# A change to a kernel

A Trainium2 kernel in Tile. Each change is traced through the code before it is run; then its result is given, and at the end why.

## The inputs

From the reference program:

~~~python
D_MODEL = 1024
BATCH = 1
SEQ = 1024
DEPTH = 2
GRID_W = 64
CTX_LEN = 256
CHUNK = 128
WINDOW = 128
HEAD_DIM = 64
N_GROUPS = 4
GROUP_WIDTH = D_MODEL // N_GROUPS
MIX_WIDTH = N_GROUPS * GROUP_WIDTH
N_HEADS = GROUP_WIDTH // HEAD_DIM
N_KV_HEADS = N_HEADS // 2
KV_WIDTH = N_KV_HEADS * HEAD_DIM
IN_SPLITS = (2 * GROUP_WIDTH, GROUP_WIDTH,
             GROUP_WIDTH, GROUP_WIDTH, GROUP_WIDTH, GROUP_WIDTH,
             GROUP_WIDTH, KV_WIDTH, KV_WIDTH, GROUP_WIDTH,
             GROUP_WIDTH, KV_WIDTH, KV_WIDTH, GROUP_WIDTH)
IN_WIDTH = 11 * GROUP_WIDTH + 4 * KV_WIDTH
ROPE_BASE = 10000.0
RMS_EPS = 1e-6
ATTN_SCALE = HEAD_DIM ** -0.5
NEG_INF = -1e30
kernel_name = 'hybrid_parallel_group_flow_block'
_drawn_inputs = setup_inputs
def setup_inputs(seed: int = 0) -> dict:
    key = jax.random.key(seed)
    ks = jax.random.split(key, 20)
    f32 = jnp.float32
    nrm = lambda k, shape, s: jax.random.normal(k, shape, f32) * s
    base_rate = jnp.asarray(np.log(-np.log(1.0 - 2.0 ** (-5.0 - np.arange(N_HEADS)))), f32)
    return {
        'x': nrm(ks[0], (BATCH, SEQ, D_MODEL), 1.0),
        'c': nrm(ks[1], (BATCH, D_MODEL), 1.0),
        'ctx': nrm(ks[2], (BATCH, CTX_LEN, D_MODEL), 1.0),
        'c_ctx': nrm(ks[3], (D_MODEL,), 1.0),
        'norm_gain': 1.0 + nrm(ks[4], (DEPTH, D_MODEL), 0.02),
        'w_mod': nrm(ks[5], (DEPTH, D_MODEL, 3 * D_MODEL), 0.5 * D_MODEL ** -0.5),
        'b_mod': nrm(ks[6], (DEPTH, 3 * D_MODEL), 0.01),
        'w_in': nrm(ks[7], (DEPTH, D_MODEL, IN_WIDTH), D_MODEL ** -0.5),
        'w_out': nrm(ks[8], (DEPTH, MIX_WIDTH, D_MODEL), MIX_WIDTH ** -0.5),
        'mlp_mix': nrm(ks[9], (DEPTH, N_HEADS, CHUNK, CHUNK), CHUNK ** -0.5),
        'mlp_bias': 1.0 + nrm(ks[10], (DEPTH, N_HEADS, CHUNK), 0.1),
        'ret_decay_fwd': base_rate + nrm(ks[11], (DEPTH, N_HEADS), 0.05),
        'ret_decay_bwd': base_rate + nrm(ks[12], (DEPTH, N_HEADS), 0.05),
        'ret_norm': 1.0 + nrm(ks[13], (DEPTH, N_HEADS, HEAD_DIM), 0.02),
        'attn_q_norm': 1.0 + nrm(ks[14], (DEPTH, HEAD_DIM), 0.02),
        'attn_k_norm': 1.0 + nrm(ks[15], (DEPTH, HEAD_DIM), 0.02),
        'swa_q_norm': 1.0 + nrm(ks[16], (DEPTH, HEAD_DIM), 0.02),
        'swa_k_norm': 1.0 + nrm(ks[17], (DEPTH, HEAD_DIM), 0.02),
        'swa_sink': nrm(ks[18], (DEPTH, N_HEADS), 0.5),
    }
def setup_inputs(seed=0):
    import zlib
    import numpy as np
    out = dict(_drawn_inputs(seed))
    spreads = {}
    factors = {'norm_gain': 8.0,
     'b_mod': 5.959,
     'mlp_bias': 5.8,
     'ret_norm': 52.703,
     'attn_q_norm': 8.0,
     'attn_k_norm': 8.0,
     'swa_q_norm': 8.0,
     'swa_k_norm': 8.0,
     'swa_sink': 8.0}
    for name, (base, spread) in spreads.items():
        noise = np.random.default_rng([zlib.crc32(name.encode()), seed]).standard_normal(out[name].shape)
        drawn = base * np.exp(spread * noise) if base else spread * noise
        out[name] = jnp.asarray(drawn.astype(out[name].dtype))
    for name, factor in factors.items():
        out[name] = (out[name] * factor).astype(out[name].dtype)
    return out
~~~

## The kernel

This version passes the check below. Parts that the changes do not touch are left out, as marked.

~~~python
import heapq
from collections import deque
from contextlib import ExitStack
import numpy as np
import concourse.bacc as bacc
import concourse.bass as bass
import concourse.tile as tile
from concourse import mybir
from concourse.bass_utils import run_bass_kernel_spmd
F32 = mybir.dt.float32
F32R = mybir.dt.float32r
BF16 = mybir.dt.bfloat16
F16 = mybir.dt.float16
AF = mybir.ActivationFunctionType
ALU = mybir.AluOpType
AX = mybir.AxisListType
DEPTH = 2
# ... lines 18 to 24 stand in the diff
MASKS = [None, None, 0, None, 1]
PLAN = ("W0", "W1", "X0", "X1", "B1", "N1", "F1", "X2", "B0", "N0", "W2", "N2", "F0", "Z1", "Z2", "R0", "W3", "Z0", "M01", "B2", "S0",
        "M02", "X3", "W4", "M00", "F2", "N3", "R1", "B3", "P01", "F3", "R3", "Z3", "M11", "P02", "W5", "X4", "S1", "P00", "M10", "B4", "M12", "R2",
        "M03", "M13", "P11", "F4", "B5", "N4", "P03", "S2", "W6", "P12", "W7", "P10", "L", "F5", "Z4", "M20", "M22", "P13", "M04", "M21", "B6",
        "B7", "M24", "M23", "S3", "F6", "M14", "P21", "F7", "M32", "K", "P22", "M30", "M31", "M34", "P20", "P23", "P04", "P30", "P31", "P14", "P32",
        "M33", "P24", "P33", "P34")
GAP = 2
CHAIN = (1, 1, 1, 1)
PM = 6
TERMS = ((0, 0), (0, 1), (1, 0))
CHUNKS = ((0, 4), (4, 4), (8, 2))
P_SCALE = 16384.0
P_LOG = float(np.log(P_SCALE))
QK_SCALE = 4096.0
GELU_C = 0.7978845608028654
# ... lines 40 to 46 stand in the diff
    for p in range(2):
        a, b = r(128 * p, 128 * p + 128), r(64 * p, 64 * p + 64)
        cols[f"C{p}"] = np.concatenate([1792 + a, 2048 + b, 2176 + b])
        cols[f"D{p}"] = np.concatenate([2560 + a, 2816 + b, 2944 + b])
        cols[f"ua{p}"] = np.concatenate([a, 512 + a])
        cols[f"Bb{p}"] = np.concatenate([768 + a, 1536 + a])
    return cols
def _constants():
    f = np.float32
    p = np.arange(128)
    parts = {}
    parts["ident"] = np.eye(128, dtype=f)
    sel = np.zeros((128, 2), f)
    sel[[0, 32, 64, 96], 0] = 1.0
    sel[[1, 33, 65, 97], 1] = 1.0
    parts["sel"] = sel
    parts["colj"] = np.stack([127 - p, p], axis=1).astype(f)
    t = np.arange(1024)
    inv = (f(1.0) / (f(10000.0) ** (np.arange(0, 32, 2, dtype=f) / f(32)))).astype(f)
    ar = (t // 64).astype(f)[:, None] * inv[None, :]
    ac = (t % 64).astype(f)[:, None] * inv[None, :]
    ang = np.concatenate([ar, ar, ac, ac], axis=-1).astype(f)
    sign = np.where((np.arange(64) % 32) < 16, -1.0, 1.0)
    for name, a in (("cos", np.cos(ang.astype(np.float64))), ("sin", np.sin(ang.astype(np.float64)) * sign)):
        a = a.astype(f).reshape(8, 128, 64)
        parts[name] = np.concatenate([a[:, :, :32].transpose(1, 0, 2).reshape(128, 256), a[0, :, 32:]], axis=1)
    d = p[None, :] - p[:, None]
    parts["da"] = np.maximum(d, 0).astype(f)
    parts["db"] = np.maximum(-d, 0).astype(f)
    parts["rf"] = np.broadcast_to(p[None, :] + 1, (128, 128)).astype(f)
    parts["rb"] = np.broadcast_to(128 - p[None, :], (128, 128)).astype(f)
    mask = np.zeros((128, 5, 128), f)
    i, j = p[:, None], p[None, :]
    mask[:, 2] = np.where(j >= i, 0.0, -1e30)
    mask[:, 4] = np.where(j <= i, 0.0, -1e30)
    parts["mask"] = mask.reshape(128, 640)
    where, n = {}, 0
    for k, a in parts.items():
        where[k] = (n, n + a.shape[1])
        n += a.shape[1]
    return np.concatenate(list(parts.values()), axis=1).astype(f), where
def build(nc, tc, A, dbg=None):
    with ExitStack() as es, tc.manual_schedule():
        Program(nc, tc, A, es, dbg or {}).run()
class Program:
    def __init__(self, nc, tc, A, es, dbg):
        self.tc, self.A = tc, A
        self.V, self.S, self.G, self.T, self.SP = dbg.get("engines", (nc.vector, nc.scalar, nc.gpsimd, nc.tensor, nc.sync))
        pool = lambda n, **k: es.enter_context(tc.tile_pool(name=n, bufs=1, **k))
        self.cp, self.wp, self.gp = pool("const"), pool("w"), pool("gen")
        self.dp = pool("scratch", space=bass.MemoryType.DRAM)
        self.pp = pool("ps", space=bass.MemoryType.PSUM)
        self.uid = 0
        self.n = self.seq = self.next = 0
        self.due, self.jobs = [], deque()
        self.lc = [None] * DEPTH
        self.mods = [{} for _ in range(DEPTH)]
        self.ready = [-1] * NT
# ... lines 105 to 117 left out
    def tile(self, pool, shape, dt, tag, n, bufs=1):
        return pool.tile(list(shape), dt, tag=tag, name=self.nm(n), bufs=bufs)
    def ga(self, shape=(128, 512), dt=F32, n="ga"):
        return self.tile(self.gp, shape, dt, "ga", n, BUFS["ga"])
    def gv(self, shape=(128, 512), dt=F32, n="gv"):
        return self.tile(self.gp, shape, dt, "gv", n, BUFS["gv"])
    def gg(self, shape=(128, 512), dt=F32, n="gg"):
        return self.tile(self.gp, shape, dt, "gg", n, BUFS["gg"])
    def gd(self, shape=(128, 512), dt=F32, n="gd"):
        return self.tile(self.gp, shape, dt, "gd", n, BUFS["gd"])
    def sm(self, e, n="sm"):
        return self.tile(self.gp, (128, 8 if e == "g" else 16), F32, "sm" + e, n, BUFS["sm"])
    def pj(self, n="pj"):
        return self.tile(self.pp, (128, 512), F32, "pj", n, 2)
    def pm(self, n="pm", hold=1):
        for i in range(hold + 1):
            self.banks[self.n + i] = self.banks.get(self.n + i, 0) + 1
        return self.tile(self.pp, (128, 512), F32, "pm", n, PM)
    def later(self, d, fn):
        self.seq += 1
        heapq.heappush(self.due, (self.n + d, self.seq, fn))
# ... lines 139 to 145 left out
    def hook(self):
        self.n += 1
        while self.due and self.due[0][0] <= self.n:
            heapq.heappop(self.due)[2]()
        self.lows = [x for x in self.lows if x > self.n + CHAIN[0]]
        if self.jobs and self.n >= self.next and self.banks.get(self.n, 0) + 3 <= PM and len(self.lows) < 2:
            self.lows.append(self.n + sum(CHAIN))
            fn, gap = self.jobs.popleft()
            fn()
            self.next = max(self.next, self.n - 2) + gap
    def drain(self):
        while self.due or self.jobs:
            self.hook()
    def load_raw(self, g, q):
        if g < len(self.groups):
            r = self.raws[g, q] = self.tile(self.wp, (128, 512), F32, "raw", "raw", 4)
# ... lines 162 to 170 left out
    def next_group(self, mod=None):
# ... lines 172 to 175 left out
        if mod is not None:
            box = {}
            self.later(5, lambda: self.mod_load(mod, box))
            def products():
                self.mod_products(mod, box["raw"], box)
# ... lines 181 to 193 left out
    def unit_a(self, W, pair, last=False, layer=None, tiles=(0, 1)):
        ps = self.pj("ua")
        tail = self.tail() if last else {}
        steps = [(i, k) for k in range(KT) for i in tiles] if last else [(i, k) for i in tiles for k in range(KT)]
        for j, (i, k) in enumerate(steps):
            if j % 4 == 0:
                self.hook()
# ... lines 201 to 207 left out
    def unit_b(self, W, b, ch, last=False):
        t0, n = CHUNKS[ch]
        ps = self.pj("ub")
        tail = self.tail() if last else {}
        for k in range(KT):
            if k % (2 if n == 4 else 4) == 0:
                self.hook()
# ... lines 215 to 220 left out
    def constants(self):
# ... lines 222 to 243 left out
        self.HT = cp.tile([128, NT, KT, 2, 128], F32R, name="HT")
        dp = self.dp
        self.x1 = dp.tile([NL, 128, 1024], F32, name="x1")
        self.mxd = [dp.tile([NT, 128, KT, 128], F32, name=f"mxd{l}") for l in range(DEPTH)]
        self.gated = [dp.tile([2, 1024], F32, name=f"gate{l}") for l in range(DEPTH)]
        self.sgd = [dp.tile([2, 2, 128, NT * 128], F32, name=f"silu{l}") for l in range(DEPTH)]
        self.svd = [dp.tile([2, 128, NT * 128], F32, name=f"svt{l}") for l in range(DEPTH)]
    def more_constants(self):
        cw, c = self.cw, self.A["consts"]
        self.SP.dma_start(out=self.cst[:, self.first:], in_=c[:, self.first:self.small])
        for o, w in ((0, 512), (512, 128)):
            mf = self.gd(n="mf")
# ... lines 256 to 264 left out
    def mod_load(self, mod, box):
        l, n = mod
        box["raw"] = []
        for q in range(4):
            r = self.tile(self.wp, (128, 512), F32, "raw", "raw", 4)
            self.SP.dma_start(out=r.rearrange("p (a b) -> p a b", a=2), in_=self.A["wmod"][l, n][:, 2 * q:2 * q + 2, :])
            box["raw"].append(r)
        if n >= 8:
            o = 256 * (n - 8)
            box["gb"] = self.gd(n="gb")
            self.SP.dma_start(out=box["gb"][0:2, 0:256], in_=self.A["bmodgate"][l][:, o:o + 256])
    def mod_products(self, mod, raw, box):
        ps = box["ps"] = self.pm("mod")
        for h in range(2):
            for q in range(4):
                self.T.matmul(ps[32 * q:32 * q + 32, 0:256], self.cond[:, 2 * q + h, :], raw[q][:, 256 * h:256 * h + 256],
                              start=(h == 0), stop=(h == 1))
    def mod_evac(self, mod, box):
        box["ms"] = self.ga(n="ms")
        self.S.activation(box["ms"][:, 0:256], box["ps"][:, 0:256], AF.Copy)
    def mod_finish(self, mod, box):
# ... lines 286 to 288 left out
        if n < 8:
# ... lines 290 to 295 left out
            else:
                t = self.sm("v", "mt")
# ... lines 298 to 301 left out
        else:
            self.T.matmul(pc[0:2, 0:256], self.sel, ms[:, 0:256], start=True, stop=True)
            gb = box["gb"]
            box["go"] = self.gv(n="go")
# ... lines 306 to 311 left out
    def rstd(self, ss, n, inv):
        t, r = self.sm("g", "rt"), self.sm("g", "rr")
# ... lines 314 to 316 left out
    def evac(self, ps, n=512):
        o = self.ga(n="ev")
# ... lines 319 to 323 left out
    def norm_pair(self, l, pair, xr, steps, ss, x):
        V, S, G = self.V, self.S, self.G
        m, c = self.mods[l], (0 if pair < 4 else 1)
        st = self.sm("v", "nss")
        V.reduce_sum(st[:, 0:2], ss.rearrange("p (n i) -> p i n", i=2), axis=AX.X)
        r = self.rstd(st[:, 0:2], 2, 1.0 / 1024)
# ... lines 330 to 339 left out
        def shift(q, pt):
            k0 = 2 * q
            hf = self.ga(n="hf")
# ... lines 343 to 349 left out
            V.tensor_copy(hi, hv)
            self.e("hlow").tensor_sub(lo, hv, hi.bitcast(F32))
            if q == 3:
                self.ready[2 * pair] = self.ready[2 * pair + 1] = l
        for q in range(4):
            self.later(steps[0] + q * steps[3], lambda q=q: part(q))
    def layer_consts(self, l):
        A, V, S, SP, cp = self.A, self.V, self.S, self.SP, self.cp
        lc = self.lc[l] = {}
        t = lambda shape, n, tag=None: self.tile(cp, shape, F32, tag or n, n)
        mr = self.gd(n="mixr")
        SP.dma_start(out=mr.rearrange("p (h j) -> p h j", h=4), in_=A["mix"][l].rearrange("h i j -> i h j"))
        lt = t((128, 410), "lconst")
        SP.dma_start(out=lt[:, 0:406], in_=A["lconst"][l])
        gains = {"C": lt[:, 0:192], "D": lt[:, 192:384]}
        mb, rn, lg, lq, sk = (lt[:, i:j] for i, j in ((384, 388), (388, 390), (390, 398), (398, 402), (402, 410)))
        lc["gain"], lc["c"] = gains, {}
        lc["sink"], lc["nsink"], lc["mbias"], lc["rn"] = sk[:, 0:4], sk[:, 4:8], mb, rn
        self.later(3 if l else 1, lambda: self.layer_tables(l, gains, rn, lg, lq, sk, mr))
    def layer_tables(self, l, gains, rn, lg, lq, sk, mr):
        V, S, cp, lc = self.V, self.S, self.cp, self.lc[l]
        t = lambda shape, n, tag=None: self.tile(cp, shape, F32, tag or n, n)
        for typ in "CD":
            gn, mx = gains[typ], t((128, 8), f"gmx{typ}")
            g3 = gn.rearrange("p (h d) -> p h d", d=64)
            V.tensor_reduce(mx[:, 0:3], g3, axis=AX.X, op=ALU.max, apply_absolute_value=True)
            V.tensor_scalar(mx[:, 0:3], mx[:, 0:3], 1.0 / QK_SCALE, 1e-30, ALU.mult, ALU.max)
            V.reciprocal(mx[:, 3:6], mx[:, 0:3])
            V.tensor_mul(g3, g3, mx[:, 3:6].unsqueeze(2).to_broadcast([128, 3, 64]))
            V.tensor_scalar(mx[:, 6:7], mx[:, 1:2], mx[:, 2:3], 0.125, ALU.mult, ALU.mult)
            V.tensor_scalar(mx[:, 7:8], mx[:, 6:7], -1.0, None, ALU.mult)
            lc["c"][typ] = (mx[:, 6:7], mx[:, 7:8])
        V.tensor_scalar(sk[:, 4:8], sk[:, 0:4], -1.0, None, ALU.mult)
        V.tensor_scalar(rn, rn, 0.5, None, ALU.mult)
        mt = lc["mixT"] = t((128, 4, 128), "mixT")
        kd = t((128, 2, 4), "kd")
        S.activation(lg, lg, AF.Exp)
        S.activation(lq, lq, AF.Exp)
        V.tensor_scalar(lg, lg, -1.0, None, ALU.mult)
        V.tensor_scalar(lq, lq, -1.0, None, ALU.mult)
        cd = t((128, 4), "cd")
        S.activation(cd, lq, AF.Exp, scale=128.0)
        for fb in range(2):
            V.tensor_scalar(kd[:, fb, :], lg[:, 4 * fb:4 * fb + 4], self.colj[:, fb:fb + 1], None, ALU.mult)
        S.activation(kd, kd, AF.Exp)
        lc["kd"], lc["cd"], lc["lg"], lc["lq"] = kd, cd, lg, lq
        def mix():
            pt = self.pm("mixp")
            self.turn(pt, mr, 4, "mix")
            V.tensor_copy(mt.rearrange("p h j -> p (h j)"), pt)
        self.later(7, mix)
    def decay_tables(self, l):
        V, S, lc = self.V, self.S, self.lc[l]
# ... lines 403 to 409 stand in the diff
            for h in range(4):
                tb = self.gv(n="tb")
                V.tensor_scalar(tb[:, :128], db, lg[:, 4 + h:5 + h], None, ALU.mult)
                V.scalar_tensor_tensor(dec[:, h, :], da, lg[:, h:h + 1], tb[:, :128], ALU.mult, ALU.add)
            self.later(3, exps)
        def exps():
            S.activation(dec, dec, AF.Exp)
            for p in range(2):
                for fb in range(2):
                    S.activation(qd[:, p, fb, :], rf if fb == 0 else rb, AF.Exp, scale=lq[:, 2 * p + fb:2 * p + fb + 1])
        self.later(3, products)
    def nchunks(self):
        return 2 if self.last else 3
    def order(self):
        return (0, 1) if self.last else (2, 0, 1)
    def branches(self, l):
        self.l, self.last = l, l == DEPTH - 1
        st = {}
        for gi, g in enumerate(GROUPS):
            mod = None
            if l == 0 and 1 <= gi <= 12:
                mod = (0, 7 + gi) if gi < 5 else (1, gi - 5)
            elif l == 1 and 1 <= gi < 5:
                mod = (1, 7 + gi)
            start = l == 0 and gi == 0
            W = None if start else self.next_group(mod)
            if l == 1 and gi == 0:
                self.later(3, lambda: self.layer_consts(l))
            if l == 0 and gi == 4:
                self.later(8, lambda: self.mod_setup(1))
            p = int(g[-1]) if g[-1].isdigit() else 0
            if g[0] in "CD":
                self.qkv_group(W, g[0], p, start)
            elif g in ("gg", "sg"):
                self.gate_group(W, 0 if g == "gg" else 1)
            elif g == "v":
                self.v_group(W)
# ... lines 447 to 457 stand in the diff
        self.finish_branches()
# ... lines 459 to 465 stand in the diff
            kvT = self.evac(ps, 256)
            self.when_bank(2, lambda: back(kvT))
        def back(kvT):
            pt = self.pm("kvx")
            self.turn(pt, kvT, 2, "kvx")
            self.later(1, lambda: first(4, pt, 1))
        def first(pair, ps, nh=3):
            w = 64 * nh
            raw = self.evac(ps, 2 * w + 128)[:, :2 * w + 128].rearrange("p (t c) -> p t c", t=2)
            sq = self.ga((128, 2, w), n="sq")
            S.activation(sq, raw[:, :, 0:w], AF.Square)
            S.activation(vf[:, 2 * pair:2 * pair + 2, :], raw[:, :, w:w + 64], AF.Copy)
            self.later(1, lambda: second(pair, raw, sq, nh))
        def second(pair, raw, sq, nh):
# ... lines 480 to 486 stand in the diff
            V.tensor_mul(qn.rearrange("p t (h d) -> p t h d", d=64), raw[:, :, 0:w].rearrange("p t (h d) -> p t h d", d=64),
                         r[:, 0:2 * nh].rearrange("p (t h) -> p t h", t=2).unsqueeze(3).to_broadcast([128, 2, nh, 64]))
# ... lines 489 to 495 stand in the diff
            for c, t in enumerate((a[:, 2 * pair:2 * pair + 2, :].unsqueeze(2), a[:, 8:9, :].unsqueeze(2))):
                E.tensor_mul(out[:, :, :, 32 * c:32 * c + 32], x[:, :, :, 32 * c:32 * c + 32], t.to_broadcast([128, 2, 3, 32]))
        def fourth(pair, qg):
            sw = self.ga((128, 12, 2, 16), n="sw")
            qv = qg.rearrange("p t (a b f) -> p (t a) b f", b=2, f=16)
            for b in range(2):
                S.activation(sw[:, :, b, :], qv[:, :, 1 - b, :], AF.Copy)
            qr = self.gv((128, 2, 192), n="qr")
            turned_by(V, qr.rearrange("p t (h d) -> p t h d", d=64), qg.rearrange("p t (h d) -> p t h d", d=64), self.cos, pair)
            self.later(1, lambda: fifth(pair, sw, qr))
        def fifth(pair, sw, qr):
            rt = self.gg((128, 2, 192), n="rt")
            turned_by(G, rt.rearrange("p t (h d) -> p t h d", d=64), sw.rearrange("p (t h a) b f -> p t h (a b f)", t=2, h=3), self.sin, pair)
            self.later(0, lambda: added(pair, qr, rt))
        def added(pair, qr, rt):
# ... lines 511 to 517 stand in the diff
            if nh == 3:
                S.activation(st[:, :, 0:2, 0:64], q4, AF.Copy)
            S.activation(kv(2), k4, AF.Copy)
            self.later(1, lambda: seventh(pair, st, q4, k4, kv))
        def seventh(pair, st, q4, k4, kv):
            nonlocal qk
            if qk is None:
                qk = self.tile(self.ap, (128, NT, 4, 128), F16, "qkt", "qkt", 2)
            if q4 is not None:
                self.e("qlow").tensor_sub(st[:, :, 0:2, 64:128], q4, st[:, :, 0:2, 0:64])
            self.e("klow").tensor_sub(kv(3), k4, kv(2))
            self.later(1, lambda: turned(pair, st, q4 is None))
        def turned(pair, st, keys):
            if keys:
                for t in range(2):
                    self.SP.dma_start_transpose(out=qk[:, 2 * pair + t, 2:4, :], in_=st[:, t, 2:4, :].rearrange("p b j -> p (b j)"))
            else:
                self.SP.dma_start_transpose(out=qk[:, 2 * pair:2 * pair + 2, :, :].rearrange("p t b j -> p (t b) j"),
                                            in_=st.rearrange("p t b j -> p (t b j)"))
        def largest():
            vm = self.sm("v", "vm")
            V.tensor_reduce(vm[:, 0:1], vf.rearrange("p t d -> p (t d)"), axis=AX.X, op=ALU.max, apply_absolute_value=True)
            self.when_bank(2, lambda: spread(vm))
        def spread(vm):
            pt = self.pm("vx", 2)
            self.T.matmul(pt[:, 0:128], vm[:, 0:1].to_broadcast([128, 128]), self.ident, start=True, stop=True)
            self.later(1, lambda: scales(pt))
        def scales(pt):
            vs = self.sm("v", "vs")
            V.reduce_max(vs[:, 2:3], pt[:, 0:128], axis=AX.X)
            V.tensor_scalar(vs[:, 0:1], vs[:, 2:3], 1.0 / P_SCALE, 1e-30, ALU.mult, ALU.max)
            V.reciprocal(vs[:, 1:2], vs[:, 0:1])
            V.tensor_scalar(inv, vs[:, 0:1], 0.5, None, ALU.mult)
            self.later(1, lambda: split(vs))
        def split(vs):
            nonlocal vh
            vh = self.tile(self.ap, (128, NT, 128), F16, "vh", "vh", 2)
            S.activation(vh[:, :, 0:64], vf, AF.Identity, scale=vs[:, 1:2], bias=self.zero)
            self.later(1, lambda: V.scalar_tensor_tensor(vh[:, :, 64:128], vf, vs[:, 1:2], vh[:, :, 0:64], ALU.mult, ALU.subtract))
        def queue():
            for ch in range(self.nchunks()):
                t0, n = CHUNKS[ch]
                box = {}
                for t in range(t0, t0 + n):
                    self.attend(typ, p, qk, lambda: vh, inv, t, t0, n, box)
        if start:
            self.start(first)
        pairs = () if start else (4, 0, 1, 2, 3) if self.last and (typ, p) != ("C", 0) else range(5)
        for pair in pairs:
            if self.last and pair == 4:
                context(self.unit_b(W, 1, 2, pair == pairs[-1]))
# ... lines 569 to 576 stand in the diff
            keys, masks = [8, 9], [None] * 2
        elif typ == "C":
            keys, masks = list(range(NT)), [None] * NT
        else:
            keys, masks = [8, 9, t], [None] * 3
            if t > 0:
                keys.insert(2, t - 1)
                masks.insert(2, 0)
            if t < NL - 1:
                keys.append(t + 1)
                masks.append(1)
        if len(keys) == NT:
            for h in range(2):
                self.jobs.append((lambda h=h: self.scores(typ, p, qk, vh, inv, t, t0, n, box, [h], keys, masks), GAP))
        else:
            self.jobs.append((lambda: self.scores(typ, p, qk, vh, inv, t, t0, n, box, [0, 1], keys, masks), GAP))
    def scores(self, typ, p, qk, vh, inv, t, t0, n, box, heads, keys, masks):
        V, S, G, T, SP = self.V, self.S, self.G, self.T, self.SP
        l, lc, nk = self.l, self.lc[self.l], len(keys)
        nh, ws, w = len(heads), 128 * nk, 128 * nk * len(heads)
        parts = [keys] * 2 if nh == 2 else [keys[:5], keys[5:]]
        sp = [self.pm("S", CHAIN[0]) for _ in range(0, w, 512)]
        for s in range(nh):
            i = 0
            while i < nk:
                o, m = s * nk + i, 1
                while i + m < nk and keys[i + m] == keys[i] + m and (o + m) % 4:
                    m += 1
                for b in (2, 3):
                    c = 128 * (o % 4)
                    T.matmul(sp[o // 4][:, c:c + 128 * m], qk[:, t, heads[s], :], qk[:, keys[i]:keys[i] + m, b, :], start=(b == 2), stop=(b == 3))
                i += m
        self.later(CHAIN[0], lambda: largest())
        def largest():
            cn = lc["c"][typ][1]
            mx = self.sm("v", "mx")
            P = self.tile(self.ap, (128, 1280), F32, "P", "P", 2)
            col = 4
            for s in range(nh):
                first, i = col, 0
                while i < nk:
                    o, m = s * nk + i, 1
                    mk = self.mask_of(masks, i, 1)
                    while i + m < nk and (o + m) % 4 and self.mask_of(masks, i, m + 1) is not None:
                        m += 1
                        mk = self.mask_of(masks, i, m)
                    c = 128 * (o % 4)
                    V.tensor_tensor_reduce(out=P[:, 128 * o:128 * (o + m)], in0=sp[o // 4][:, c:c + 128 * m], in1=mk,
                                           scale=1.0, scalar=-3e38, op0=ALU.add, op1=ALU.max, accum_out=mx[:, col:col + 1])
                    col += 1
                    i += m
                top = mx[:, first:first + 1]
                if col > first + 1:
# ... lines 630 to 633 left out
                else:
                    V.tensor_scalar(mx[:, s:s + 1], top, cn, lc["nsink"][:, 2 * p + heads[s]:2 * p + heads[s] + 1], ALU.mult, ALU.min)
            if typ == "D":
                V.tensor_scalar(mx[:, 0:nh], mx[:, 0:nh], P_LOG, None, ALU.add)
            self.later(CHAIN[1], lambda: exp(P, mx))
        def exp(P, mx):
            if "sum" not in box:
                box["sum"] = self.sm("s", "sum")
            for s, h in enumerate(heads):
                sv, col = box["sum"], 2 * (t - t0) + h
                S.activation(P[:, ws * s:ws * s + ws], P[:, ws * s:ws * s + ws], AF.Exp, scale=lc["c"][typ][0], bias=mx[:, s:s + 1], accum_out=sv[:, col:col + 1])
                if typ == "D":
                    S.activation(sv[:, 8 + col:9 + col], lc["sink"][:, 2 * p + h:2 * p + h + 1], AF.Exp, bias=mx[:, s:s + 1])
            self.later(CHAIN[2], lambda: high(P))
        def high(P):
            hls, o = [], 0
            for ks in parts:
                m = 128 * len(ks)
                HL = self.tile(self.ap, (128, 1280), F16, "HL", "HL", 4)
# ... lines 653 to 656 left out
        def low(P, hls):
            pt = self.tile(self.ap, (128, 2, 10, 128), F16, "PT", "PT", 3)
# ... lines 659 to 665 left out
        def values(pt):
            if vh() is None:
# ... lines 668 to 670 left out
            for i, ks in enumerate(parts):
                s = i if nh == 2 else 0
                for j, kt in enumerate(ks):
                    for pl in range(2):
                        m = 128 - 64 * pl
                        T.matmul(O[:, 128 * s:128 * s + m], pt[:, i, pl * len(ks) + j, :], vh()[:, kt, 0:m],
                                 start=(s == i and j == 0 and pl == 0),
                                 stop=(j == len(ks) - 1 and pl == 1 and (nh == 2 or i == 1)))
            self.later(1, lambda: out(O))
        def out(O):
            if "M" not in box:
                box["M"] = self.ga(n="M")
            M, c = box["M"], 128 * (t - t0) + 64 * heads[0]
            ov = O[:, :128 * nh].rearrange("p (h s d) -> p h s d", h=nh, s=2)
            mv = M[:, c:c + 64 * nh].rearrange("p (h d) -> p h d", h=nh)
            S.activation(mv, ov[:, :, 0, :], AF.Copy)
            self.later(0, lambda: add(M, mv, ov))
        def add(M, mv, ov):
            V.tensor_add(mv, mv, ov[:, :, 1, :])
            if t == t0 + n - 1 and heads[-1] == 1:
                gt = self.gd(n="gt")
                SP.dma_start(out=gt[:, :128 * n], in_=self.sgd[l][0 if typ == "C" else 1, p, :, 128 * t0:128 * (t0 + n)])
                sv, rs = box["sum"], self.sm("v", "rs")
# ... lines 694 to 705 left out
        def gate(pt, gt):
            m = self.gv(n="mg")
# ... lines 708 to 720 left out
    def silu2(self, ps, n, then):
        raw = self.evac(ps, n)
        th = self.ga(n="th")
        self.S.activation(th[:, :n], raw[:, :n], AF.Tanh, scale=0.5)
        def fin():
            o = self.gv(n="sl")
            self.V.scalar_tensor_tensor(o[:, :n], th[:, :n], 1.0, raw[:, :n], ALU.add, ALU.mult)
            then(o)
        self.later(2, fin)
    def gelu2(self, ps, n, then):
        raw = self.evac(ps, n)
        w = self.ga(n="gsq")
        self.S.activation(w[:, :n], raw[:, :n], AF.Square)
        def poly():
            self.e("gelu1").tensor_scalar(w[:, :n], w[:, :n], 0.044715, 1.0, ALU.mult, ALU.add)
            self.e("gelu2").tensor_mul(w[:, :n], w[:, :n], raw[:, :n])
            self.S.activation(w[:, :n], w[:, :n], AF.Tanh, scale=GELU_C)
            self.later(2, fin)
        def fin():
            o = self.gv(n="ge")
            self.V.scalar_tensor_tensor(o[:, :n], w[:, :n], 1.0, raw[:, :n], ALU.add, ALU.mult)
# ... lines 742 to 751 left out
    def v_group(self, W):
        V, S, T = self.V, self.S, self.T
        lc = self.lc[self.l]
        def mix(g, pair):
            mo = self.pm("mo")
            mv, gv = (a.rearrange("p (c h d) -> p c h d", c=2, d=64) for a in (mo, g))
            for h in range(4):
                T.matmul(mv[:, :, h, :], lc["mixT"][:, h, :], gv[:, :, h, :], start=True, stop=True)
            self.later(0, lambda: bias(mo, pair))
        def bias(mo, pair):
            sv = self.gv(n="sv")
            for c in range(2):
                V.scalar_tensor_tensor(sv[:, 256 * c:256 * c + 256].rearrange("p (h d) -> p h d", d=64),
                                       mo[:, 256 * c:256 * c + 256].rearrange("p (h d) -> p h d", d=64), 0.5,
                                       lc["mbias"].unsqueeze(2).to_broadcast([128, 4, 64]), ALU.mult, ALU.add)
# ... lines 767 to 778 left out
        for pair in pairs:
            ps = self.unit_a(W, pair, last=pair == 3)
            self.gelu2(ps, 512, lambda g, pair=pair: self.later(1, lambda: mix(g, pair)))
    def ua_group(self, W, p):
        V, G, l = self.V, self.G, self.l
        for ch in self.order():
# ... lines 785 to 789 left out
            def got_g(g, box=box, t0=t0, n=n, w=w):
                m = self.gv(n="mm")
                V.scalar_tensor_tensor(m[:, :w], box["u"][:, :w], 0.25, g[:, :w], ALU.mult, ALU.mult)
                sv = self.gd(n="svl")
# ... lines 794 to 808 left out
    def ret_v_group(self, W, st):
        vt = st["v"] = self.tile(self.ap, (128, NT, 256), F32, "qkt", "vt", 2)
        for pair in (4, 0, 1, 2, 3):
            ps = self.unit_a(W, pair, last=pair == 3)
            self.S.activation(vt[:, 2 * pair:2 * pair + 2, :].rearrange("p t c -> p (t c)"), ps, AF.Copy)
    def ret_k_group(self, W, st):
        V, S, T, lc = self.V, self.S, self.T, self.lc[self.l]
        kT = st["k"] = self.tile(self.ap, (128, 2, NT * 128), F32, "qkt", "kT", 2)
        vt = st["v"]
        kvs = [self.tile(self.ap, (128, NT, 2, 64), F32, "P", "kv", 2) for _ in range(2)]
        sts = st["st"] = [self.tile(self.ap, (128, NT, 2, 64), F32, "PT", "st", 3) for _ in range(2)]
        st["S"] = set()
# ... lines 821 to 825 left out
        def scale(p, ch, pk):
# ... lines 827 to 829 left out
            V.tensor_mul(kf[:, 0, :n], pkv, lc["kd"][:, 0, 2 * p:2 * p + 2].unsqueeze(1).unsqueeze(3).to_broadcast([128, n, 2, 64]))
            for h in range(2):
                S.activation(kf[:, 1, :n, h, :], pkv[:, :, h, :], AF.Identity, scale=lc["kd"][:, 1, 2 * p + h:2 * p + h + 1], bias=self.zero)
# ... lines 833 to 844 left out
        def keep(p, ch, po):
# ... lines 846 to 853 left out
            else:
                scan(p, range(6, 9), range(2, 5))
                self.later(1, lambda: scan(p, (), range(5, 9)))
                self.later(1, lambda: st["S"].add(p))
        def scan(p, fwd, bwd):
            steps = [(0, fs[s], fs[s + 1]) for s in fwd], [(1, bs[s], bs[s + 1]) for s in bwd]
            both = [x for i in range(max(map(len, steps))) for y in steps for x in y[i:i + 1]]
            for fb, a, b in both:
                V.scalar_tensor_tensor(sts[p][:, b, fb, :], sts[p][:, a, fb, :], lc["cd"][:, 2 * p + fb:2 * p + fb + 1],
# ... lines 863 to 869 left out
    def ret_out_group(self, W, p, st):
        V, S, G, T, lc = self.V, self.S, self.G, self.T, self.lc[self.l]
        order = ((1, 0) if p == 0 else (0, 1)) if self.last else (2, 0, 1)
        kT, vt, states = st["k"][:, p, :], st["v"], st["st"][p]
        def ready(qT, ch, box):
            if p not in st["S"] or st.get("busy"):
                self.later(1, lambda: ready(qT, ch, box))
                return
            st["busy"] = True
            t0, n = CHUNKS[ch]
            pcs = [self.pm("sc", 2) for _ in range(2)]
            for t in range(t0, t0 + n):
                for h in range(2):
                    i = 128 * (t - t0)
                    T.matmul(pcs[h][:, i:i + 128], kT[64 * h:64 * h + 64, 128 * t:128 * t + 128],
                             qT[64 * h:64 * h + 64, i:i + 128], start=True, stop=True)
            qf = []
            for fb, E in ((0, V), (1, G)):
                q = self.tile(self.ap, (128, 512), F32, "HL", "qf", 4)
                E.tensor_mul(q[:, :128 * n].rearrange("p (t j) -> p t j", t=n), qT[:, :128 * n].rearrange("p (t j) -> p t j", t=n),
                             lc["qd"][:, p, fb, :].unsqueeze(1).to_broadcast([128, n, 128]))
                qf.append(q)
            self.later(1, lambda: decay(pcs, qf, ch, box))
        def decay(pcs, qf, ch, box):
            n = CHUNKS[ch][1]
            sc = self.tile(self.ap, (128, 2, 512), F32, "kf", "sc", 2)
            for h in range(2):
                V.tensor_mul(sc[:, h, :128 * n].rearrange("p (t j) -> p t j", t=n), pcs[h][:, :128 * n].rearrange("p (t j) -> p t j", t=n),
                             lc["dec"][:, 2 * p + h, :].unsqueeze(1).to_broadcast([128, n, 128]))
            self.later(1, lambda: outs(sc, qf, ch, box))
        def outs(sc, qf, ch, box):
            t0, n = CHUNKS[ch]
            st["busy"] = False
            ys = [self.pm("y", 6) for _ in range(2)]
            for i in range(n):
                o = slice(64 * i, 64 * i + 64)
                for h in range(2):
                    T.matmul(ys[h][:, o], sc[:, h, 128 * i:128 * i + 128], vt[:, t0 + i, 128 * p + 64 * h:128 * p + 64 * h + 64], start=True, stop=False)
                for fb in range(2):
                    for h in range(2):
                        r = slice(64 * h, 64 * h + 64)
                        T.matmul(ys[h][:, o], qf[fb][r, 128 * i:128 * i + 128], states[r, t0 + i, fb, :], start=False, stop=fb == 1)
            self.later(1, lambda: squares(ys, ch, box))
        def squares(ys, ch, box):
            n = CHUNKS[ch][1]
            sq = self.ga(n="ysq")
            for h in range(2):
                S.activation(sq[:, :128 * n].rearrange("p (t h d) -> p t h d", h=2, d=64)[:, :, h, :],
                             ys[h][:, :64 * n].rearrange("p (t d) -> p t d", d=64), AF.Square)
            self.later(1, lambda: sums(ys, sq, ch, box))
        def sums(ys, sq, ch, box):
            n = CHUNKS[ch][1]
            s8 = self.sm("v", "ys")
            V.reduce_sum(s8[:, :2 * n], sq[:, :128 * n].rearrange("p (t d) -> p t d", d=64), axis=AX.X)
            r = self.rstd(s8[:, :2 * n], 2 * n, 1.0 / 64)
# ... lines 925 to 931 stand in the diff
                V.tensor_mul(yv[:, :, h, :], ys[h][:, :64 * n].rearrange("p (t d) -> p t d", d=64), rv[:, :, h].unsqueeze(2).to_broadcast([128, n, 64]))
            self.later(1, lambda: turn(yr, ch, box))
        def turn(yr, ch, box):
            yt = self.pm("yt")
            self.turn(yt, yr, CHUNKS[ch][1], "y")
            self.later(1, lambda: gate(yt, ch, box))
        def gate(yt, ch, box):
            t0, n = CHUNKS[ch]
            w = 128 * n
            m = self.gv(n="ym")
            V.scalar_tensor_tensor(m[:, :w], yt[:, :w], lc["rn"][:, p:p + 1], box["rg"][:, :w], ALU.mult, ALU.mult)
            self.later(2, lambda: self.store_mixed(BLOCKS[f"B{p}"], t0, n, m))
        for ch in order:
            box = {}
            qT = self.evac(self.unit_b(W, 0, ch), 128 * CHUNKS[ch][1])
            self.later(1, lambda qT=qT, ch=ch, box=box: ready(qT, ch, box))
            ps = self.unit_b(W, 1, ch, ch == order[-1])
            def got(o, box=box):
                box["rg"] = o
            self.silu2(ps, 128 * CHUNKS[ch][1], got)
    def split_mixed(self, t0, n, k0, nk, src):
        hi, lo = (self.HT[:, t0:t0 + n, k0:k0 + nk, s, :] for s in range(2))
        if nk == 1:
            hi, lo, src = (a.rearrange("p t k j -> p (t k) j") for a in (hi, lo, src))
        elif n == 1:
            hi, lo, src = (a.rearrange("p t k j -> p (t k) j") for a in (hi, lo, src))
        self.S.activation(hi, src, AF.Copy)
        self.e("mlow").tensor_sub(lo, src, hi.bitcast(F32))
    def load_mixed(self, t, k0, nk):
        mr = self.gd(n="mr")
        self.SP.dma_start(out=mr[:, :128 * nk], in_=self.mxd[self.l][t, :, k0:k0 + nk, :].rearrange("p k j -> p (k j)"))
        self.later(2, lambda: self.split_mixed(t, 1, k0, nk, mr[:, :128 * nk].rearrange("p (t k j) -> p t k j", t=1, k=nk)))
    def finish_branches(self):
        while self.jobs:
            self.hook()
    def project(self, l, x_in):
        V, G, SP, A, last = self.V, self.G, self.SP, self.A, self.last
        npair = 4 if last else 5
        rp = self.swap(f"res{l}")
        if True:
            XR = [rp.tile([128, 2, 1024], F32, name=f"xr{l}_{i}") for i in range(npair)]
            gb = [rp.tile([128, 1024], F32, name=f"gb{l}_{c}") for c in range(1 if last else 2)]
            if not last:
                room = [rp.tile([128, 2, 1024], F32, name="xn")] + XR
            self.squares = [rp.tile([128, 8], F32, name=f"sq{l}_{i}") for i in range(0 if last else npair)]
            def load_gate(c, lo, hi):
                SP.dma_start(out=gb[c][:, lo:hi], in_=self.gated[l][c:c + 1, lo:hi].to_broadcast([128, hi - lo]))
            def load_x(pair, lo, hi):
                SP.dma_start(out=XR[pair][:, :, lo:hi], in_=x_in(pair)[:, :, lo:hi])
            self.later(1, lambda: load_gate(0, 0, 256))
            self.later(10, lambda: load_gate(0, 256, 1024))
            if not last:
                self.later(8, lambda: load_gate(1, 0, 256))
# ... lines 985 to 1000 left out
    def residual(self, l, n, pair, tiles, ps, xr, gb, room):
        m, i = len(tiles), tiles[0]
        tm = self.gv((128, 2, 256), n="tm")[:, 0:m, :]
# ... lines 1004 to 1010 left out
        else:
            ss = self.squares[pair]
            def squares():
                for i in range(2):
                    self.S.activation(self.ga((128, 512), BF16, n="junk")[:, 0:256], xs[:, i, :], AF.Square, accum_out=ss[:, 2 * n + i:2 * n + i + 1])
# ... lines 1016 to 1031 left out
    def start(self, first):
        A, V, S, G, T, SP = self.A, self.V, self.S, self.G, self.T, self.SP
# ... lines 1034 to 1040 left out
        def stats(pair):
            x = xt[pair]
            ss = self.sm("sv"[pair % 2], "nss")
            for i in range(2):
                if pair % 2:
                    V.tensor_tensor_reduce(out=self.gv((128, 1024), BF16, n="junk"), in0=x[:, i, :], in1=x[:, i, :], scale=1.0, scalar=0.0,
                                           op0=ALU.mult, op1=ALU.add, accum_out=ss[:, i:i + 1])
                else:
                    S.activation(self.ga((128, 1024), BF16, n="junk"), x[:, i, :], AF.Square, accum_out=ss[:, i:i + 1])
# ... lines 1050 to 1059 left out
        def modulate(q, pair):
# ... lines 1061 to 1066 left out
            hf = self.ga(n="hf")
# ... lines 1068 to 1085 left out
        def behind(q, pair):
            if q == 3:
                last(pair)
                self.hook()
# ... lines 1090 to 1092 left out
        def last(n):
            if n == 0:
                self.ready = [0] * NT
# ... lines 1096 to 1111 left out
def layout(x, c, ctx, c_ctx, norm_gain, w_mod, b_mod, w_in, w_out, mlp_mix, mlp_bias,
# ... lines 1113 to 1116 left out
    perm = np.concatenate([cols[g] for g in GROUPS])
# ... lines 1118 to 1120 left out
    pair = np.stack([f.reshape(2, 2, 2), b.reshape(2, 2, 2)], axis=-1)
# ... lines 1122 to 1146 left out
~~~

## The check

Each version is built for the chip and then run in the instruction-level simulator with its race detector on. The run must end, and the outputs must be finite and agree with the reference within bounds. A version can fail by a data race, a semaphore race, a deadlock, NaN or inf, wrong values, a read of memory that it has not written, or a refusal by the build. The simulator fills memory that was never written with NaN and refuses most reads of bytes that still belong to an earlier tile. Tile gives a tile its slot at its first write; tiles of one tag take their slots in the order in which the code first writes them, while other ready work may be reordered; a deadlock over slots is found when the kernel is built.

## Change 1, to the kernel above

~~~diff
--- before.py
+++ after.py
@@ -18,7 +18,7 @@
 NL = 8
 NT = 10
 KT = 8
-GROUPS = ["C0", "gg", "C1", "sg", "D0", "v", "D1", "ua0", "Bv", "Bk", "Bb0", "Bb1", "ua1"]
+GROUPS = ["C0", "gg", "C1", "sg", "D0", "D1", "v", "ua0", "Bv", "Bk", "Bb0", "Bb1", "ua1"]
 BLOCKS = {"A0": 0, "B0": 1, "B1": 2, "C0": 3, "C1": 4, "D0": 5, "D1": 6, "A1": 7}
 BLOCK_ORDER = [0, 2, 3, 4, 5, 6, 7, 1]
 NG = len(GROUPS)
@@ -40,7 +40,7 @@
 LOWS = (8, 6)
 ENGINES = {"qslow0": "G", "qslow1": "G", "sclow0": "V", "sclow1": "V", "qlow": "V", "klow": "G", "wilow0": "G", "wilow1": "G", "wilow2": "G", "wilow3": "G", "wtlow0": "G", "wtlow1": "V", "wtlow2": "G", "wtlow3": "V", "wolow0": "G", "wolow1": "G", "wolow2": "G", "wolow3": "G", "gelu1": "G", "gelu2": "V",
            "hlow": "V", "msum": "G", "ynorm": "V", "res": "V", "rope": "G", "mlow": "V"}
-BUFS = {"ga": 5, "gv": 4, "gg": 2, "gd": 4, "sm": 4}
+BUFS = {"ga": 4, "gv": 5, "gg": 2, "gd": 4, "sm": 4}
 def _group_columns():
     r = np.arange
     cols = {"gg": r(2304, 2560), "sg": r(3072, 3328), "v": r(256, 512), "Bk": r(1024, 1280), "Bv": r(1280, 1536)}
@@ -403,7 +403,7 @@
         tab = self.gd(n="tab")
         self.SP.dma_start(out=tab, in_=self.A["consts"][:, self.cw["da"][0]:self.cw["da"][0] + 512])
         da, db, rf, rb = (tab[:, 128 * i:128 * i + 128] for i in range(4))
-        dec = lc["dec"] = self.tile(self.gp, (128, 4, 128), F32, "vf", "dec", 1)
+        dec = lc["dec"] = self.tile(self.gp, (128, 4, 128), F32, "vf", "dec", 2)
         qd = lc["qd"] = self.tile(self.ap, (128, 2, 2, 128), F32, "vh", "qd", 2)
         lg, lq = lc["lg"], lc["lq"]
         def products():
@@ -447,11 +447,11 @@
             elif g[:2] == "ua":
                 self.ua_group(W, p)
             elif g == "Bv":
+                while self.jobs:
+                    self.hook()
                 self.later(8, lambda: self.decay_tables(l))
                 self.ret_v_group(W, st)
             elif g == "Bk":
-                while self.jobs:
-                    self.hook()
                 self.ret_k_group(W, st)
             else:
                 self.ret_out_group(W, p, st)
@@ -459,7 +459,7 @@
     def qkv_group(self, W, typ, p, start=False):
         V, S, G = self.V, self.S, self.G
         l = self.l
-        vf = self.tile(self.gp, (128, NT, 64), F32, "vf", "vf", 1)
+        vf = self.tile(self.gp, (128, NT, 64), F32, "vf", "vf", 2)
         inv = self.tile(self.gp, (128, 1), F32, f"inv{typ}{p}", "inv", 1)
         qk, vh = None, None
         def context(ps):
@@ -480,7 +480,7 @@
             ss = self.sm("v", "ss")
             V.reduce_sum(ss[:, 0:2 * nh].rearrange("p (t h) -> p t h", t=2), sq.rearrange("p t (h d) -> p t h d", d=64), axis=AX.X)
             r = self.rstd(ss[:, 0:2 * nh], 2 * nh, 1.0 / 64)
-            self.later(2, lambda: third(pair, raw, r, nh))
+            self.later(1, lambda: third(pair, raw, r, nh))
         def third(pair, raw, r, nh):
             w = 64 * nh
             qn = self.gv((128, 2, w), n="qn")
@@ -489,7 +489,7 @@
             qg = self.gg((128, 2, w), n="qg")
             G.tensor_mul(qg, qn, self.lc[l]["gain"][typ][:, 192 - w:192].unsqueeze(1).to_broadcast([128, 2, w]))
             if pair < 4:
-                self.later(2, lambda: fourth(pair, qg))
+                self.later(1, lambda: fourth(pair, qg))
             else:
                 self.later(1, lambda: sixth(pair, qg, nh))
         def turned_by(E, out, x, a, pair):
@@ -511,7 +511,7 @@
             self.e("rope").tensor_add(qr, qr, rt)
             self.later(2, lambda: sixth(pair, qr))
         def sixth(pair, qr, nh=3):
-            st = self.tile(self.gp, (128, 2, 4, 128), F16, "st", "st", 2)
+            st = self.ga((128, 2, 4, 128), F16, n="st")
             q4 = qr[:, :, 0:128].rearrange("p t (h d) -> p t h d", d=64) if nh == 3 else None
             k4 = qr[:, :, 64 * nh - 64:64 * nh].unsqueeze(2).to_broadcast([128, 2, 2, 64])
             kv = lambda b: st[:, :, b, :].rearrange("p t (u d) -> p t u d", u=2)
@@ -569,8 +569,8 @@
             else:
                 first(pair, self.unit_a(W, pair, last=pair == pairs[-1], layer=l))
         late = 4 if self.last and pairs[-1] == 4 else 0
-        self.later(late + (15 if start else 3), largest)
-        self.later(late + (24 if start else 12), queue)
+        self.later(late + (20 if start else 3), largest)
+        self.later(late + (22 if start else 10), queue)
     def attend(self, typ, p, qk, vh, inv, t, t0, n, box):
         l = self.l
         if t >= NL:
@@ -925,7 +925,7 @@
             self.later(2, lambda: scale(ys, r, ch, box))
         def scale(ys, r, ch, box):
             n = CHUNKS[ch][1]
-            yr = self.tile(self.ap, (128, 512), F32, "vh", "yr", 2)
+            yr = self.gv(n="yr")
             yv = yr[:, :128 * n].rearrange("p (t h d) -> p t h d", h=2, d=64)
             rv = r[:, :2 * n].rearrange("p (t h) -> p t h", h=2)
             for h in range(2):
~~~

### Trace

1. Hunks in order.
 - GROUPS: D1 moves ahead of v.
 - BUFS: ga 5 to 4, gv 4 to 5.
 - dec: tag vf, bufs 2.
 - Job drain: moves from Bk to Bv, ahead of `decay_tables`.
 - vf: bufs 2.
 - `third` and `fourth`: each due one hook earlier.
 - st: leaves tag st (2 slots) for ga.
 - largest/queue: delays 15/24 become 20/22 at the start, 3/12 become 3/10 elsewhere.
 - yr: leaves tag vh (2 slots) for gv.

2. Group order. `layout` builds `perm` from GROUPS, so the weight columns follow. The mod tuples use `gi`, not the group name. v still precedes ua0, and it needs `mixT`, set up at the layer's start. Each branch is identified by its own `p` and `typ`. No index breaks.

3. Space and shapes. st is 2*4*128 F16 = 2048 bytes, the same as a 512-column F32 ga tile. yr is 2048 bytes, the same as gv. Tag st frees 2*2048 bytes, vf adds one slot of 2560 bytes, and ga and gv cancel. The printed changes total 1536 bytes less. Both users of vf name 2 bufs. No refusal here.

4. Does the shorter chain still meet its readers? Count from `first` at 0: second 1, third 2, fourth 3, fifth 4, added 4, sixth 6, seventh 7, turned 8. `queue` comes at 10, so the `dma_start_transpose` calls precede the scores in program order, and Tile makes the waits. Before, turned was at 10 and queue at 12. The start's queue drops by the same two hooks. For a trailing context pair `late` is 4 and pair 4 skips fourth and fifth: turned is 5 after its `first`, within 14. This closes, as far as the printed lines reach.

5. Does `largest` read a complete vf? In normal groups `first` writes vf at 0 and largest reads at 3. At the start it moves later, 15 to 20, which is safer. `split` then falls at 24 at the earliest. The first job pops at 22 and reaches values after the CHAIN steps, and `if vh() is None:` guards that. Closed by the guard, though its body is left out.

6. vf slots with D0 and D1 adjacent. D1's `first` writes vf 4 hooks after D0's last unit, while D0's `split` comes about 5 or more after it. With one slot D1's write would be traced before D0's last readers. With two slots D1 takes C1's slot, whose readers were long since issued. The change supplies exactly what the reorder needs.

7. qkt has 2 slots. D1's qk must take C1's slot, so all C1 scores must be issued before D1's first `turned`. Is that so in layer 0? Each group is 20 hooks (five `unit_a` of 4, or two passes of `unit_b` at 4+4+2). Put C0's end at 0: gg 0-20, C1 20-40, sg 40-60, D0 60-80, D1 80-100. C has 16 jobs for t<8 (two per tile) and 2 context jobs, 18 in all; C0 and C1 make 36.

8. Pops. `self.next = max(self.next, self.n - 2) + gap`, with `len(self.lows) < 2`. The start gives hooks 22, 24, 25, 27, 28, 30; job k (from 0) lies on 20+2k from k=4 on. C1's queue at 50 arrives before C0's last pop at 54. The last C1 job, k=35, pops at 90. D1's first pair has `first` at 84 and turned at 92. The matmuls of `scores` are traced at the pop, so the last reader precedes the new writer by 2 hooks. A bank stall of a hook or two is caught up, because `next` keeps its grid. The margin is thin but positive. D0's write at 72 against C0's last pop at 54 is easy.

9. The same in layer 1. C0 is 18 hooks, queue at 18+14=32, 16 jobs, last at about 60. C1 spans 34-52, queue at 62, last pop at 30+2*31=92. D1 starts at 86. Its context `unit_b` ends at 88, `back` is at 90 at the earliest, first 91, third 93, sixth 94, seventh 95, turned 96. Again the reader at 92 comes before the writer at 96. If banks delayed the jobs by more than the catch-up, the SP transpose would wait for matmuls traced later, which could be a deadlock. The printed counts do not reach that.

10. vh slots. D1's vh is written after hook 103 in layer 0, when C1's values, from a pop at 90, are past. qd is written in `exps`, 8+3+3=14 hooks after the drain. The drain empties the job list, and values follow a pop by roughly nine hooks. D0's vh is read out by then. Closed.

11. Drain at Bv. vt takes D0's qkt slot and kT D1's. All scores have been issued before Bv, so dropping the drain at Bk is covered, unless `queue` for D1 were still due. It is due 10 hooks after D1, while v and ua0 come between. Closed. The retention of D1 jobs past Bv, which the former order allowed, is gone, so kvs (tag P) and sts (tag PT) also find old readers issued.

12. ga with four slots, in a qkv group. raw lives 0-2, sq 0-1, sw 3-4, st 6-8, and the next `first` is at 4. At 4, fifth runs in the hook before `first`. At 6, st meets the next raw; at 7, st meets the next sw; at 8, turned runs before `first`. So the chain holds 2 slots at once. M holds one, leaving one for `ms` or for a second M in its closing steps. Two M tiles plus `ms` plus the chain would be 5. The lines that end M and time mod_evac are left out, so this remains an open risk. The shortening of raw and of sq-to-sw spacing limits it.

13. silu2 and gelu2 each hold raw plus one for a few hooks; with M and `ms` that is 4 where the two do not overlap. In the retention output, a 4-tile chunk has ysq at 4-5 beside raw and th; qT is read in `ready` one hook after its evac once `p` is in `st["S"]`; with `ms` again 4. It likely fits.

14. gv with five. yr is live from scale at r+6 to turn at r+7. rg lives from about a+6 (a+4 for the short chunk) to gate at r+8, and ym from there to its store. Three together at most without a wait, and one or two more rg if `ready` is held back. Five slots cover it. yr's halves h=0 and h=1 are both written over 128*n columns, and `self.turn` takes the same n. No unwritten read.

15. Engines and hazards. st as a ga tile is written by S, V and G and read by a DMA transpose on SP; it stays a 2-byte SBUF tile. All transposes still issue from SP, so the Trainium skill's DMA page, which warns against two transposing streams at once, is not touched. No PSUM allocation changes; `banks` accounting still gates jobs.

16. Weighing. The riskiest new access is D1's first transpose into C1's qk slot, closed by the last C1 `scores` at hook 90 against 92, and at 92 against 96 in layer 1. Second is the ga ring of four with M, `ms` and st, partly unseen. Either would show as a deadlock. The matching of vf 2, the moved drain and the shortened chain meets every need found, so a pass is the forecast.

Verdict before the run: it passes the check (chance of passing: 69 in 100).

### Result

The version passed the check.

## Why change 1 passed

A near version deadlocked:

~~~text
DeadlockException: Deadlock detected!
Tile vf_721_3781 (needed by I-3973, InstActivation from kernel.py::477) is waiting for a slot of tag 'vf' of pool 'gen' (bufs=1); all of that tag's slots are held by vf_546_2854.
Tile mod_792_4164 (needed by I-4165, InstMatmult from kernel.py::280) is waiting for a slot of tag 'pm' of pool 'ps' (bufs=6); all of that tag's slots are held by O_758_3975, O_778_4075, S_775_4054, S_776_4055, S_777_4056, S_788_4141.
If the tiles on a line above must be live at the same time, raise bufs= for their tag or give some of them another tag.
  line 1143, in kernel: with tile.TileContext(nc) as tc:
~~~

From that version to this one:

~~~diff
--- before.py
+++ after.py
@@ -404,5 +404,5 @@
         self.SP.dma_start(out=tab, in_=self.A["consts"][:, self.cw["da"][0]:self.cw["da"][0] + 512])
         da, db, rf, rb = (tab[:, 128 * i:128 * i + 128] for i in range(4))
-        dec = lc["dec"] = self.tile(self.gp, (128, 4, 128), F32, "vf", "dec", 1)
+        dec = lc["dec"] = self.tile(self.gp, (128, 4, 128), F32, "vf", "dec", 2)
         qd = lc["qd"] = self.tile(self.ap, (128, 2, 2, 128), F32, "vh", "qd", 2)
         lg, lq = lc["lg"], lc["lq"]
@@ -460,5 +460,5 @@
         V, S, G = self.V, self.S, self.G
         l = self.l
-        vf = self.tile(self.gp, (128, NT, 64), F32, "vf", "vf", 1)
+        vf = self.tile(self.gp, (128, NT, 64), F32, "vf", "vf", 2)
         inv = self.tile(self.gp, (128, 1), F32, f"inv{typ}{p}", "inv", 1)
         qk, vh = None, None
~~~

The change puts D0 and D1 next to each other in `GROUPS`, and this is where it could most easily have broken. In layer 0, take D0's last `first` at hook 80. D1's first pair takes four hooks, so `S.activation(vf[:, 2 * pair:2 * pair + 2, :], ...)` on D1's new tile is traced at 84. D0's `largest` is at 83, `scales` at 86 at the earliest, `split` at 87 and the subtraction at 88. The last two still read D0's vf.

The line that keeps this right is `vf = self.tile(self.gp, (128, NT, 64), F32, "vf", "vf", 2)`.

The near version asks for one slot. Its message says that an activation needs vf_721 while vf_546 holds the only slot. The tiles are likely D1's and D0's, the only adjacent pair of such groups. The slot is freed only by readers traced behind that activation, and `split` is itself an activation on the same engine. The full `pm` tag is likely a consequence: `out` empties O with activations on that engine.

The deciding rule comes from the message: tiles of one tag live together need that many bufs, or some of them another tag. In the kernel before the change v stood between D0 and D1, so one slot was enough.

On a chip. No chip run of this version is shown, and a pass in the simulator leaves that open.

The trace in hindsight. The forecast was right, and step 6 decided it: the write 4 hooks after D0's last unit against a `split` at 5 or more, which is what the near run shows. The recounts agree: turned at 8, queue at 10, job k at 20+2k from k=4 on (the first four pops lie at 22, 24, 25 and 27), C1's last pop at 90 against 92 and at 92 against 96, and 1536 bytes less. Step 16 ranks the qk slot above vf, though the near run broke at vf. The pass settles the doubts about four ga slots and the thin qk margin for this build only. Steps 7 to 9 assume unprinted hooks in the gate groups and no long bank stall. Steps 12 and 13 rest on left-out lines for M and ms.

To carry over. When a reorder makes two groups that share a one-slot tag adjacent, count the hooks from the first group's last reader, delayed callbacks included, to the second group's first write. If the write is traced first, check that the tag has two slots.
